# A change to a kernel

A Trainium2 kernel in raw Bass. Each change is traced through the code before it is run; then its result is given, and at the end why.

## The inputs

From the reference program:

~~~python
D_MODEL = 1024
BATCH = 1
SEQ = 512
DEPTH = 2
WINDOWS = (128, 512, 2048)
DILATIONS = (1, 4, 16)
N_GROUPS = 3
HEADS_PER_GROUP = 8
HEAD_DIM = 128
N_ATTN_HEADS = N_GROUPS * HEADS_PER_GROUP
ATTN_OUT_WIDTH = HEADS_PER_GROUP * HEAD_DIM
QKV_WIDTH = N_GROUPS * 3 * HEADS_PER_GROUP * HEAD_DIM
NUM_BUCKETS = 32
MAX_DISTANCE = 2048
LRU_WIDTH = D_MODEL
LRU_BLOCKS = 4
LRU_BLOCK_WIDTH = LRU_WIDTH // LRU_BLOCKS
LRU_CONV_WIDTH = 4
LRU_C = 8.0
D_FF = 3 * D_MODEL
FFN_CONV_WIDTH = 3
RMS_EPS = 1e-6
NEG_INF = -1e30
N_ATTN_LAYERS = (DEPTH + 1) // 2
N_LRU_LAYERS = DEPTH // 2
CHUNK = 64
Q_BLOCK = 128
N_MEM = 256
EPS = 1e-6
DA_HEADS = 4
DA_DIM = 64
DA_VDIM = 2 * DA_DIM
SB_HEADS = 4
SB_DIM = 64
MLA_HEADS = 4
MLA_NOPE = 64
MLA_ROPE = 32
MLA_V = 64
MLA_Q_RANK = 256
MLA_KV_RANK = 128
ROPE_THETA = 10000.0
MAX_DISTANCE_2 = 128
MEM_HEADS = 4
MEM_DIM = 64
D_FF_2 = 4 * D_MODEL
MIX_WIDTH = DA_HEADS * DA_VDIM + SB_HEADS * SB_DIM + MLA_HEADS * MLA_V
def setup_inputs(seed=0):
    out = dict(first_inputs(seed))
    for name, value in second_inputs(seed + 1).items():
        if name != "x":
            out[name + "_2"] = value
    return out
def setup_inputs(seed=0):
    import zlib
    import numpy as np
    out = dict(_drawn_inputs(seed))
    spreads = {}
    factors = {'lru_ga_b': 8.0,
     'lru_gx_b': 8.0,
     'rel_bias_2': 4.768,
     'mix_norm_g_2': 8.0,
     'da_q_norm_g_2': 8.0,
     'da_k_norm_g_2': 8.0,
     'da_lambda_2': 5.4,
     'da_subln_g_2': 8.0,
     'sb_out_g_2': 8.0,
     'mla_cq_norm_g_2': 8.0,
     'mla_ckv_norm_g_2': 8.0,
     'mla_q_norm_g_2': 8.0,
     'mla_k_norm_g_2': 8.0,
     'mla_out_g_2': 8.0,
     'memx_norm_g_2': 8.0,
     'mem_norm_g_2': 8.0,
     'mem_q_norm_g_2': 8.0,
     'mem_k_norm_g_2': 8.0,
     'ffn_norm_g_2': 6.582}
    for name, (base, spread) in spreads.items():
        noise = np.random.default_rng([zlib.crc32(name.encode()), seed]).standard_normal(out[name].shape)
        drawn = base * np.exp(spread * noise) if base else spread * noise
        out[name] = __import__('jax').numpy.asarray(drawn.astype(out[name].dtype))
    for name, factor in factors.items():
        out[name] = (out[name] * factor).astype(out[name].dtype)
    return out
~~~

## The kernel

This version passes the check below. Parts that the changes do not touch are left out, as marked.

~~~python
from contextlib import ExitStack, contextmanager
import numpy as np
import concourse.bass as bass
from concourse import mybir
F32 = mybir.dt.float32
F32R = mybir.dt.float32r
ACT = mybir.ActivationFunctionType
ALU = mybir.AluOpType
AX_X = mybir.AxisListType.X
P = 128
D = 1024
S = 512
KC = D // P
TT = S // P
# ... lines 15 to 62 left out
        self.turn = self.loops = 0
# ... lines 64 to 72 left out
        self.turn = (self.turn + 1) % len(self.scratch)
# ... lines 74 to 83 left out
        before, looped = dict(self.seen), dict(self.looped)
# ... lines 85 to 138 left out
def shape_constants():
# ... lines 140 to 150 left out
    freqs = np.float32(10000.0) ** (-np.arange(half, dtype=np.float32) / np.float32(half))
    ang = np.arange(S, dtype=np.float32)[None, :] * freqs[:, None]
    cos, sin = np.cos(ang), np.sin(ang)
    rope = np.zeros((P, 2, S), np.float32)
    rope[:SUB, 0] = 1.0
    rope[SUB:MLA_W, 0] = np.concatenate([cos, cos])
    rope[SUB:MLA_W, 1] = np.concatenate([sin, sin])
    turn = np.zeros((P, P), np.float32)
    for j in range(half):
        turn[SUB + half + j, SUB + j] = -1.0
        turn[SUB + j, SUB + half + j] = 1.0
    pos = np.arange(P)
# ... lines 163 to 173 stand in the diff
           [12 * P + part * 2 * P for part in range(3)] + [18 * P, 19 * P, 20 * P] +
# ... lines 175 to 181 stand in the diff
            ("lru_gx_b", 8), ("lru_lambda", 8), ("mix_norm_g_2", 16), ("memx_norm_g_2", 16), ("mem_norm_g_2", 16),
            ("ffn_norm_g_2", 16), ("da_subln_g_2", 2), ("mla_cq_norm_g_2", 4), ("mla_ckv_norm_g_2", 2)]
# ... lines 184 to 197 left out
def build_program(nc, t, out):
    with ExitStack() as ctx:
# ... lines 200 to 206 stand in the diff
            "gate_done xb_ready xb_hi xb_lo lam_act lam_dve gate_full r_done a_done w_mid w_done v_done mult_done b_mid scanned hs32 "
            "out_full out_act out_dve stored "
            "rope_in mem_in mn_ready mn_stored mn_in m_hi m_lo f2_full f2_copied f2_stored bias2_spread lam2_d lam2_a lam2_full bd_in bd_cut "
            "hn_sq hn_rstd hn_norm hn_hi hn_lo om_full po_full po_freed a_mid rot_full "
            "l_sum mla_norm mla_ln kr_in rope_done mla_sq l_abs l_done z_full a_exp sq32 ".split())
        sems = {n: ctx.enter_context(nc.semaphore(n)) for n in names}
        def sb(name, shape, dt=F32, c=ctx):
            return c.enter_context(nc.sbuf_tensor("s_" + name, shape, dt))
        bank = [ctx.enter_context(nc.psum_tensor(f"acc{n}", [P, S], F32)) for n in range(3)]
        wide = [ctx.enter_context(nc.psum_tensor(f"wide{n}", [P, 2 * S], F32)) for n in range(2)]
        misc = ctx.enter_context(nc.psum_tensor("misc", [P, S], F32))
# ... lines 218 to 221 left out
        h_lo = sb("h_lo", [P, KC, S], F32R)
        rstd = sb("rstd", [P, S])
# ... lines 224 to 230 stand in the diff
        w_lo = [sb(f"w_lo{n}", [P, KC, P], F32R) for n in range(RING_A)]
        ident, ones = square[:, IDENT, :], square[:, ONES, :]
# ... lines 233 to 247 left out
        stage = ExitStack()
# ... lines 249 to 256 left out
        sub = ExitStack()
        rows_in = sb("rows_in", [P, COL_TILES, P], F32, sub)
# ... lines 259 to 264 stand in the diff
        sub.close()
        sc = sb("sc", [P, TT, S + 2 * P], F32, stage)
        pt_hi = sb("pt_hi", [P, TT + 2, S], F32R, stage)
# ... lines 268 to 270 left out
        sub = ExitStack()
# ... lines 272 to 274 left out
        sub.close()
# ... lines 276 to 298 left out
        stage.close()
        stage = ExitStack()
        y2 = sb("y2", [P, KC, S], F32, stage)
        stage.close()
# ... lines 303 to 306 left out
        stage = ExitStack()
        raw_b = [sb("raw3", [P, KC, P], F32, stage), *raw]
        w_hi_b = [sb("w_hi3", [P, KC, P], F32R, stage), *w_hi]
        w_lo_b = [sb("w_lo3", [P, KC, P], F32R, stage), *w_lo]
        yo = sb("yo", [P, KC, S], F32, stage)
        mk_hi, mk_lo = (sb(n, [P, 2, N_MEM], F32R, stage) for n in ("mk_hi", "mk_lo"))
        mv_hi, mv_lo = (sb(n, [P, 2, N_MEM], F32R, stage) for n in ("mv_hi", "mv_lo"))
        tn = sb("tn", [P, 2, S], F32, stage)
        rs = sb("rs", [P, S], F32, stage)
        chunked = lambda ap: ap.rearrange("p k n -> p (k n)").rearrange("p (k n) -> p k n", k=KC)
        m_hi, m_lo = chunked(h_hi[:, 0:4, :]), chunked(h_lo[:, 0:4, :])
        mn = chunked(h_lo[:, 4:8, :].bitcast(F32))
        sub = ExitStack()
        ys_hi = sb("ys_hi", [P, KC, S], F32R, sub)
        sub.close()
        sub = ExitStack()
        qh, ql, kh, kl = (sb(n, [P, S], F32R, sub) for n in ("qh", "ql", "kh", "kl"))
        vh, vl = (sb(n, [P, TT, P], F32R, sub) for n in ("vh", "vl"))
        vt2, kr = (sb(n, [P, S], F32, sub) for n in ("vt2", "kr"))
        sd = sb("sd", [P, 2, TRI[TT]], F32, sub)
        ah, al = (sb(n, [P, TT, S], F32R, sub) for n in ("ah", "al"))
        od = sb("od", [P, S], F32, sub)
        rope = sb("rope", [P, 2, S], F32, sub)
        cmask = sb("cmask", [P, CHUNK], F32, sub)
        sm = sb("sm", [P, 24], F32, sub)
        part = ExitStack()
        bd = sb("bd", [P, 2 * HEADS_2, S], F32, part)
# ... lines 334 to 339 stand in the diff
        ckh, ckl = (sb(n, [P, S], F32R, sub) for n in ("ckh", "ckl"))
        sub.close()
# ... lines 342 to 345 left out
        sub = ExitStack()
# ... lines 347 to 352 left out
        sub = ExitStack()
# ... lines 354 to 357 left out
        sub = ExitStack()
# ... lines 359 to 378 left out
        def _(sp):
# ... lines 380 to 382 left out
            sp.dma_start(square[:, 0:2, :], t["c_square"][:, 0:2, :]).then_inc(sems["square_in"], 16)
# ... lines 384 to 386 left out
            sp.wait_ge(sems["zeroed"], count("zeroed"))
            for n, (rows, values) in enumerate(param_rows()):
                if n >= PARAMS_ACT:
                    sp.dma_start(rows, values).then_inc(sems["params_in"], 16)
            def unit(src, ready="unit_ready"):
                if past := count(ready, lag=3):
                    sp.wait_ge(sems[ready], past)
                dst = (raw if count.ring == "A" else raw_b)[count.slot()]
                sp.dma_start(dst[:], src).then_inc(sems[count.raw()], 16)
                count(count.raw(), 16)
                count.units += 1
            def part_unit(dst, src):
                if past := count("unit_ready", lag=3):
                    sp.wait_ge(sems["unit_ready"], past)
                sp.dma_start(dst, src).then_inc(sems[count.raw()], 16)
# ... lines 402 to 406 left out
            def bias_spread(h):
                row = b_dram.ap()[bass.ds(h, 1), 0:P * F_W].rearrange("a (p w) -> (a p) w", p=P)
                for g, (at, width) in enumerate([(0, F0_W), (F0_W, F1_W), (F0_W + F1_W, F1_W)]):
                    sp.dma_start(row[:, at:at + width],
                                 f_dram.ap()[bass.ds(g * HEADS + h, 1), at:at + width].broadcast_to([P, width])).then_inc(sems["bias_spread"], 16)
            def bias_out():
                sp.wait_ge(sems["f_stored"], count("f_stored", 16))
                bias_spread(0)
                bias_spread(1)
            def bias_out_2():
                sp.wait_ge(sems["f2_copied"], count("f2_copied", 2))
                sp.dma_start(f2_dram.ap(), f2_sb[:]).then_inc(sems["f2_stored"], 16)
                count("f2_stored", 16)
            def bias_spread_2(hm):
                if hm == 0:
                    sp.wait_ge(sems["f2_stored"], count("f2_stored", 0))
                sp.dma_start(b2_dram.ap()[hm, 0:P * F2_W].rearrange("(p w) -> p w", p=P),
                             bass.AP(tensor=f2_dram, offset=hm * F2_W, ap=[[0, P], [1, F2_W]])).then_inc(sems["bias2_spread"], 16)
                count("bias2_spread", 16)
# ... lines 426 to 432 stand in the diff
            def head(h, between=()):
# ... lines 434 to 438 left out
            with count.loop(HEADS - 2,
                            "raw_A0 raw_A1 raw_A2 unit_ready") as i:
                head(i + 1, {2 * RING_A: lambda: bias_spread(i + 2)})
# ... lines 442 to 445 left out
            def bias_tiles():
                for hm in range(2 * HEADS_2):
                    sp.dma_start(bd[:, hm, :], skewed(b2_dram.ap()[hm:hm + 1, :], P - 1, F2_W - 1, S)).then_inc(sems["bd_in"], 16)
                    count("bd_in", 16)
            def second_constants():
                sp.wait_ge(sems["bias2_spread"], count("bias2_spread", 0))
                sp.wait_ge(sems["hs32"], count("hs32", KC))
                bias_tiles()
                sp.dma_start(rope[:], t["c_rope"]).then_inc(sems["rope_in"], 16)
                sp.dma_start(cmask[:], t["c_chunks"][:, S - CHUNK:]).then_inc(sems["rope_in"], 16)
                count("rope_in", 32)
            def raw_left(n):
                if n < RING_A:
                    sp.wait_ge(sems["unit_ready"], count("unit_ready", 0, lag=RING_A - 1 - n))
# ... lines 460 to 564 left out
                pool.tensor_tensor(w_lo_of[w][:], raw[s][:], w_hi_of[w][:].bitcast(F32), ALU.subtract).then_inc(sems["unit_ready"], 1)
                pool.wait_ge(sems["unit_ready"], count("unit_ready"))
# ... lines 567 to 579 left out
                                   ALU.subtract).then_inc(sems["unit_ready"], 1)
                pool.wait_ge(sems["unit_ready"], count("unit_ready"))
# ... lines 582 to 588 left out
        def _(pe):
            count = Counts(pe)
            mm = nc.tensor.matmul
# ... lines 592 to 597 left out
                    pe.wait_ge(sems["misc_dve"], count("misc_dve"))
# ... lines 599 to 610 left out
                    pe.wait_ge(sems["acc_freed"], past)
# ... lines 612 to 619 left out
            def turn4(out, tiles, sem):
                for j, tile in enumerate(tiles):
                    args = (out[:, j * P:(j + 1) * P], tile, ident)
                    if j < len(tiles) - 1:
                        nc.tensor.transpose(*args)
                    else:
                        nc.tensor.transpose(*args).then_inc(sems[sem], 1)
                        count(sem)
            def stats():
                pe.wait_ge(sems["ss_ready"], count("ss_ready", KC))
                take_misc("act")
                mm(misc[:], ones, ss[:], start=True, stop=True).then_inc(sems["stat_full"], 1)
                count("stat_full")
            pe.wait_ge(sems["zeroed"], count("zeroed", 4))
            pe.wait_ge(sems["f_in"], count("f_in", 32))
            for n, (a, b) in enumerate([(0, S), (S, 2 * S), (2 * S, F_W)]):
                o = wide[n // 2][0:GROUPS * HEADS, (n % 2) * S:(n % 2) * S + b - a]
                mm(o, table[:, :], hot[:, a:b], start=True, stop=True).then_inc(sems["f_full"], 1)
                count("f_full")
            pe.wait_ge(sems["square_in"], count("square_in", 16))
            for c in range(KC):
                if c % (KC // 2) == 0:
                    pe.wait_ge(sems[f"x_in{c // 4}"], 16)
                if past := count("x_ready", lag=2):
                    pe.wait_ge(sems["x_ready"], past)
                turn4(bank[c % 2], [x_in[:, j, c * P:(c + 1) * P] for j in range(TT)], "t_done")
            n_dma = sum((1 + (at % P + rows - 1) // P) for at, rows, _, copies in COLS.values())
            pe.wait_ge(sems["params_in"], count("params_in", 16 * n_dma))
            if past := count("x_ready", 0):
                pe.wait_ge(sems["x_ready"], past)
            for c in range(COL_TILES):
                if past := count("cols_in", lag=2):
                    pe.wait_ge(sems["cols_in"], past)
                nc.tensor.transpose(bank[c % 2][:, 0:P], rows_in[:, c, :], ident).then_inc(sems["t_done"], 1)
                count("t_done")
            if past := count("cols_in", 0):
                pe.wait_ge(sems["cols_in"], past)
            pe.wait_ge(sems["lam2_d"], count("lam2_d"))
            count("po_freed")
# ... lines 659 to 665 stand in the diff
                    count("f2_full")
            def memory_turns(chunks):
                for c in chunks:
# ... lines 669 to 672 left out
                    turn4(wide[c % 2], [mem_in[:, j, c * P:(c + 1) * P] for j in range(2)], "t_done")
            def memory_stats():
                pe.wait_ge(sems["mn_ready"], count("mn_ready", 0))
                pe.wait_ge(sems["ss_ready"], count("ss_ready", KC))
                take_misc("act")
                mm(misc[:, 0:N_MEM], ones, ss[:, 0:N_MEM], start=True, stop=True).then_inc(sems["stat_full"], 1)
                count("stat_full")
            def scores(c):
                if past := count("wide_freed", lag=2):
                    pe.wait_ge(sems["wide_freed"], past)
# ... lines 683 to 691 left out
                    pe.wait_ge(sems["acc_freed"], past)
                turn4(misc, [vt[:, g, j * P:(j + 1) * P] for j in range(TT)], "v_turned")
            def turn_p(c):
                pe.wait_ge(sems["p_ready"], count("p_ready"))
                if past := count("wide_freed", lag=2):
                    pe.wait_ge(sems["wide_freed"], past)
# ... lines 698 to 701 left out
                    pe.wait_ge(sems["wide_freed"], past)
# ... lines 703 to 731 left out
                                pe.wait_ge(sems["unit_ready"], count("unit_ready"))
# ... lines 733 to 747 left out
                    pe.wait_ge(sems["po_freed"], count("po_freed", 0))
# ... lines 749 to 770 left out
                pe.wait_ge(sems["unit_ready"], count("unit_ready"))
                pe.wait_ge(sems["acc_freed"], count("acc_freed", lag=count.banks))
# ... lines 773 to 779 left out
                        pe.wait_ge(sems["o_lo"], count("o_lo"))
# ... lines 781 to 799 left out
                pe.wait_ge(sems["ss_ready"], count("ss_ready", KC - 1))
# ... lines 801 to 803 left out
                mm(misc[:], ones, sq[:, (KC - 1) % 2, :], start=False, stop=True, skip_group_check=True).then_inc(sems["ss_ready"], 1)
# ... lines 805 to 809 left out
                    pe.wait_ge(sems["acc_freed"], count("acc_freed", lag=count.banks))
# ... lines 811 to 823 left out
                    pe.wait_ge(sems["acc_freed"], count("acc_freed", lag=count.banks))
# ... lines 825 to 841 left out
                    pe.wait_ge(sems["acc_freed"], count("acc_freed", lag=count.banks))
# ... lines 843 to 852 left out
                    pe.wait_ge(sems["o_lo"], count("o_lo"))
# ... lines 854 to 859 left out
                    pe.wait_ge(sems["o_lo"], count("o_lo"))
# ... lines 861 to 911 left out
            def layer(i):
                half = lambda m: slice(SUB * m, SUB * (m + 1))
                def product(o, terms, sem="acc_full"):
# ... lines 915 to 917 left out
                    pe.wait_ge(sems["unit_ready"], count("unit_ready"))
                    if past := count("acc_freed", lag=count.banks):
                        pe.wait_ge(sems["acc_freed"], past)
# ... lines 921 to 930 left out
                        pe.wait_ge(sems["wide_freed"], past)
                    count.w += 1
                    return wb[(count.w - 1) % 4]
                def head_sum(which, rows=P, n=S, parts=1, first=0, squared="hn_sq"):
                    pe.wait_ge(sems[squared], count(squared, parts))
                    take_misc("act")
                    for p in range(parts):
                        args = (misc[0:rows, 0:n], square[0:rows, which, 0:rows], sq[0:rows, first + p, 0:n])
# ... lines 939 to 941 left out
                            mm(*args, start=p == 0, stop=True).then_inc(sems["stat_full"], 1)
# ... lines 943 to 946 left out
                        pe.wait_ge(sems["acc_freed"], past)
# ... lines 948 to 950 left out
                        pe.wait_ge(sems["po_freed"], past)
                    if past := count("wide_freed", 0, lag=later):
                        pe.wait_ge(sems["wide_freed"], past)
# ... lines 954 to 959 left out
                def da_scores(q):
                    w = (q + 1) * P
                    o, r = (next_wide(), next_wide()), slice(q * P, w)
                    for n, (a, b) in enumerate(((qh, kh), (qh, kl), (ql, kh))):
                        for m in range(2):
                            args = (o[m][:, 0:w], a[half(m), r], b[half(m), 0:w])
# ... lines 966 to 971 left out
                    pe.wait_ge(sems["p_ready"], count("p_ready"))
# ... lines 973 to 1007 left out
                        pe.wait_ge(sems["unit_ready"], count("unit_ready"))
                        if n < 2:
                            pe.wait_ge(sems["acc_freed"], count("acc_freed", lag=count.banks))
                        else:
                            count("acc_freed")
                            pe.wait_ge(sems["po_freed"], count("po_freed", 0))
# ... lines 1014 to 1037 left out
                def sb_scores(m, j):
                    z, r = next_wide(), slice(j * P, S)
                    kw = dict(stop=False, skip_group_check=True)
                    mm(z[:, 0:S - j * P], kh[half(m), j * P:(j + 1) * P], qh[half(m), r], start=True, **kw)
                    mm(z[:, 0:S - j * P], kh[half(m), j * P:(j + 1) * P], ql[half(m), r], start=False, **kw)
                    mm(z[:, 0:P], ident, square[:, FORBID, :], start=False, **kw)
                    mm(z[:, 0:S - j * P], kl[half(m), j * P:(j + 1) * P], qh[half(m), r], start=False,
                       **kw).then_inc(sems["wide_full"], 1)
                    count("wide_full")
# ... lines 1047 to 1062 stand in the diff
                    first()
                    sb_later(z0)
# ... lines 1065 to 1074 left out
                def memory_kv(n):
                    unit_of(m_hi, m_lo, N_MEM, (lambda k: pe.wait_ge(sems["m_lo"], count("m_lo"))) if n == 0 else None)
# ... lines 1077 to 1095 left out
                    pe.wait_ge(sems["kr_in"], count("kr_in"))
                    take_misc("dve")
                    mm(misc[0:MLA_W, :], square[0:MLA_W, TURN, 0:MLA_W], tn[0:MLA_W, 1, :], start=True,
                       stop=True).then_inc(sems["rot_full"], 1)
# ... lines 1100 to 1109 left out
                    pe.wait_ge(sems["unit_ready"], count("unit_ready", 2))
# ... lines 1111 to 1120 left out
                        pe.wait_ge(sems["acc_freed"], past)
# ... lines 1122 to 1127 left out
                        pe.wait_ge(sems["acc_freed"], past)
# ... lines 1129 to 1134 left out
                        pe.wait_ge(sems["acc_freed"], past)
                    mm(bank[count.bank()][0:MLA_W, :], square[0:MLA_W, ONES, 0:MLA_W], sq[0:MLA_W, 1, :], start=True,
                       stop=True).then_inc(sems["acc_full"], 1)
# ... lines 1138 to 1140 left out
                        pe.wait_ge(sems["acc_freed"], past)
                    o = bank[count.bank()][0:MLA_W, :]
                    mm(o, square[0:MLA_W, IDENT, 0:MLA_W], sd[0:MLA_W, 1, 0:S], start=True, stop=False)
                    mm(o, square[0:MLA_W, TURN, 0:MLA_W], vt2[0:MLA_W, :], start=False, stop=True).then_inc(sems["acc_full"], 1)
# ... lines 1145 to 1148 left out
                def mla_scores(h):
                    pe.wait_ge(sems["hn_lo"], count("hn_lo", 2))
                    (q_hi2, q_lo2), (k_hi2, k_lo2) = mla_q[h % 2], mla_k[h % 2]
                    for q in range(TT):
# ... lines 1153 to 1157 left out
                        mm(o[:, 0:w], q_lo2[:, r], k_hi2[:, 0:w], start=False, stop=True,
                           skip_group_check=True).then_inc(sems["wide_full"], 1)
# ... lines 1160 to 1167 left out
                        pe.wait_ge(sems["po_freed"], past)
                    if past := count("wide_freed", 0, lag=lag):
                        pe.wait_ge(sems["wide_freed"], past)
# ... lines 1171 to 1201 left out
                    pe.wait_ge(sems["unit_ready"], count("unit_ready"))
                    if past := count("acc_freed", lag=count.banks):
                        pe.wait_ge(sems["acc_freed"], past)
# ... lines 1205 to 1211 left out
                            pe.wait_ge(sems["o_lo"], count("o_lo"))
# ... lines 1213 to 1215 left out
                pe.wait_ge(sems["o_lo"], count("o_lo"))
# ... lines 1217 to 1241 left out
                            pe.wait_ge(sems["po_freed"], past)
                    else:
                        pe.wait_ge(sems["o_lo"], count("o_lo"))
                    pe.wait_ge(sems["wide_freed"], count("wide_freed", 0, lag=later))
# ... lines 1246 to 1266 left out
                        pe.wait_ge(sems["acc_freed"], past)
# ... lines 1268 to 1270 left out
                pe.wait_ge(sems["unit_ready"], count("unit_ready"))
# ... lines 1272 to 1275 left out
                pe.wait_ge(sems["o_lo"], count("o_lo"))
                for n in range(2):
                    mem_out(count.slot(), pair[n], n, 1)
                for u in range(2):
                    if u:
                        pe.wait_ge(sems["unit_ready"], count("unit_ready"))
# ... lines 1282 to 1294 left out
                with count.loop(D_FF_2 // D - 1,
                                "acc_freed acc_full hid_lo unit_ready") as b:
# ... lines 1297 to 1305 stand in the diff
            for c in range(KC):
                if c >= 4:
                    pe.wait_ge(sems["out_act"], c - 3)
                if c == KC - 1:
                    pe.wait_ge(sems["acc_freed"], count("acc_freed", 0))
                turn4(wb[c % 4], [x[:, c, j * P:(j + 1) * P] for j in range(TT)], "out_full")
        @block.scalar
        def _(act):
# ... lines 1314 to 1316 left out
            def split(loads=1):
                if past := count("acc_full", 0):
                    act.wait_ge(sems["acc_full"], past)
# ... lines 1320 to 1322 left out
                fn(dst[:], src[:], ACT.Copy).then_inc(sems["hi_split"], 1)
# ... lines 1324 to 1328 left out
                act.wait_ge(sems["acc_full"], count("acc_full"))
# ... lines 1330 to 1333 left out
                    act.wait_ge(sems["acc_freed"], past)
            def stats(full="stat_full", new=1):
                act.wait_ge(sems[full], count(full, new))
                fn(rstd[:], misc[:], ACT.Ln, bias=eps[:, 0:1], scale=1.0 / D).then_inc(sems["misc_act"], 1)
                act.wait_ge(sems["misc_act"], count("misc_act"))
# ... lines 1339 to 1342 left out
                    act.wait_ge(sems["ss_ready"], past)
# ... lines 1344 to 1346 left out
            def next_h(gain):
                for c in range(KC):
                    act.wait_ge(sems["x_ready"], count("x_ready"))
                    fn(h_hi[:, c, :], x[:, c, :], ACT.Copy, scale=gain(c)).then_inc(sems["h_hi"], 1)
# ... lines 1351 to 1355 left out
            act.wait_ge(sems["zeroed"], count("zeroed", 4))
            for n, (rows, values) in enumerate(param_rows()):
                if n < PARAMS_ACT:
                    act.dma_start(rows, values).then_inc(sems["params_in"], 16)
            for _ in range(AHEAD):
                split()
            act.wait_ge(sems["cols_in"], count("cols_in", COL_TILES))
            next_h(lambda c: col("norm_mix_pre", c))
            split()
            act.wait_ge(sems["po_freed"], count("po_freed"))
# ... lines 1366 to 1368 left out
            act.wait_ge(sems["acc_full"], 1)
            split()
            stats()
            def memory_squares(chunks):
                for c in chunks:
                    act.wait_ge(sems["mn_ready"], count("mn_ready"))
                    act.wait_ge(sems["ss_ready"], count("ss_ready", lag=2))
# ... lines 1376 to 1378 left out
            def memory_rstd():
                act.wait_ge(sems["stat_full"], count("stat_full"))
                fn(mem_rstd[:], misc[:, 0:N_MEM], ACT.Ln, bias=eps[:, 0:1], scale=1.0 / D).then_inc(sems["misc_act"], 1)
# ... lines 1382 to 1387 stand in the diff
                count("mn_stored", 16)
            qscale = DH ** -0.5
            def bias_load(h):
                row = b_dram.ap()[bass.ds(h, 1), :]
                act.dma_start(bias[:, 0:B0_W], skewed(row, 4 * (P - 1), F_W - 4, B0_W)).then_inc(sems["bias_in"], 16)
                count("bias_in", 16)
                for n in range(2):
                    at = B0_W + n * P
                    act.dma_start(bias[:, at:at + P], skewed(row, F0_W + n * F1_W + P - 1, F_W - 1, P)).then_inc(sems["bias_in"], 16)
                    count("bias_in", 16)
            def turn_v(g):
                act.wait_ge(sems["v_turned"], count("v_turned"))
                fn(v_hi[:, g, :], misc[:], ACT.Copy).then_inc(sems["v_hi"], 1)
                act.wait_ge(sems["v_hi"], count("v_hi"))
            def rest(j):
                if j == 0:
                    turn_v(2)
                elif j <= TT:
                    act.wait_ge(sems["wide_full"], count("wide_full"))
                    c = j - 1
                    fn(pt_hi[:, :, c * P:(c + 1) * P], wide[c % 2][:, 0:6 * P].rearrange("p (k q) -> p k q", k=6),
                       ACT.Copy).then_inc(sems["pt_hi"], 1)
                    act.wait_ge(sems["pt_hi"], count("pt_hi"))
            def beside_first(j):
                if j in (3, 4):
# ... lines 1413 to 1418 stand in the diff
                        if j >= 2:
                            split()
# ... lines 1421 to 1426 left out
                    fn(dst, tmp[:, j % 2, :], ACT.Copy, scale=qscale if j % 2 == 0 else 1.0).then_inc(sems["hi_ready"], 1)
# ... lines 1428 to 1430 left out
                    elif j == 3:
                        act.wait_ge(sems["bias_spread"], count("bias_spread", 96))
                        bias_load(0)
                output()
                for c in range(TT):
                    count("wide_full")
                    act.wait_ge(sems["nmax_ready"], count("nmax_ready"))
# ... lines 1438 to 1447 left out
            def later_head(i):
                head(False)
                act.wait_ge(sems["bias_spread"], count("bias_spread", 48))
# ... lines 1451 to 1458 left out
                    fn(h_hi[:, c, :], attn_o[:, c, :], ACT.Copy).then_inc(sems["o_hi"], 1)
                    act.wait_ge(sems["o_hi"], count("o_hi"))
# ... lines 1461 to 1467 left out
            act.wait_ge(sems["misc_dve"], count("misc_dve", (GROUPS + 1) * HEADS))
# ... lines 1469 to 1551 left out
                        act.wait_ge(sems["acc_full"], acc_full0 + LRU_OUTS.index((kind, n)) + 1)
# ... lines 1553 to 1584 left out
                    act.wait_ge(sems["acc_freed"], acc_freed0 + LRU_OUTS.index(("y", j)) + 1)
# ... lines 1586 to 1652 left out
            def layer(i):
# ... lines 1654 to 1730 left out
                for h in range(HEADS_2):
# ... lines 1732 to 1743 left out
                    if h < HEADS_2 - 1:
                        head_square(tn[:, 1, :], part=1)
# ... lines 1746 to 1752 left out
                        sb_hi(0)
                        sb_hi(1)
# ... lines 1755 to 1760 stand in the diff
                        act.wait_ge(sems["wide_full"], count("wide_full"))
                        fn(sd[:, 0, w], next_wide()[:, 0:S - j * P], ACT.Abs).then_inc(sems["l_abs"], 1)
                        act.wait_ge(sems["l_abs"], count("l_abs"))
                        fn(sd[:, 0, w], sd[:, 0, w], ACT.Exp, scale=-1.0).then_inc(sems["l_abs"], 1)
# ... lines 1765 to 1770 stand in the diff
                        act.wait_ge(sems["z_full"], count("z_full"))
                        fn(sd[:, 1, w], wb[(count.w - TT + n) % 4][:, 0:S - j * P], ACT.Exp).then_inc(sems["a_exp"], 1)
                        act.wait_ge(sems["a_exp"], count("a_exp"))
                        fn(ah[:, j, j * P:], sd[:, 1, w], ACT.Copy).then_inc(sems["pt_hi"], 1)
                        act.wait_ge(sems["pt_hi"], count("pt_hi"))
# ... lines 1776 to 1786 left out
                def memory_in():
                    act.dma_start(mn, mn_dram.ap().rearrange("p (k n) -> p k n", k=KC)).then_inc(sems["mn_in"], 16)
                    count("mn_in", 16)
                def memory_split():
                    if past := count("mn_in", 0):
                        act.wait_ge(sems["mn_in"], past)
                    for c in range(KC):
                        fn(m_hi[:, c, :], mn[:, c, :], ACT.Copy, scale=gain("mem_norm_g_2", KC, c)).then_inc(sems["m_hi"], 1)
                        act.wait_ge(sems["m_hi"], count("m_hi"))
# ... lines 1796 to 1985 left out
                with count.loop(D_FF_2 // D - 1,
                                "acc_freed acc_full hi_split hid_hi hid_lo raw_B0 raw_B1 raw_B2 raw_B3 sq32") as b:
# ... lines 1988 to 1993 left out
            if past := count("misc_dve", 0):
# ... lines 1995 to 2001 stand in the diff
            for c in range(OUT_ACT):
                act.wait_ge(sems["out_full"], count("out_full"))
                fn(out_sb[:, :, c * P:(c + 1) * P], wb[c % 4].rearrange("p (t f) -> p t f", t=TT), ACT.Copy).then_inc(sems["out_act"], 1)
                act.wait_ge(sems["out_act"], count("out_act"))
        @block.vector
        def _(dve):
# ... lines 2008 to 2015 left out
            def add_square():
                dve.wait_ge(sems["sq_ready"], count("sq_ready"))
                src = sq[:, count.squares % 2, :]
                if count.squares % KC == 0:
                    nc.vector.tensor_copy(ss[:], src).then_inc(sems["ss_ready"], 1)
                else:
                    dve.wait_ge(sems["ss_ready"], count("ss_ready", 0))
                    tt(ss[:], ss[:], src, ALU.add).then_inc(sems["ss_ready"], 1)
                count("ss_ready")
                count.squares += 1
            def next_lo(c, gain):
                dve.wait_ge(sems["h_hi"], count("h_hi"))
                stt(h_lo[:, c, :], x[:, c, :], gain(c), h_hi[:, c, :].bitcast(F32), ALU.mult, ALU.subtract).then_inc(sems["h_lo"], 1)
# ... lines 2029 to 2416 left out
            def layer(i):
# ... lines 2418 to 2504 left out
                for h in range(HEADS_2):
# ... lines 2506 to 2519 left out
                    else:
# ... lines 2521 to 2532 stand in the diff
                        tt(al[:, j, j * P:], sd[:, 1, LSTART[j]:LSTART[j + 1]],
                           ah[:, j, j * P:].bitcast(F32), ALU.subtract).then_inc(sems["wide_freed"], 1)
                        count("wide_freed")
                def sb_heads(first, second, third, fourth):
# ... lines 2537 to 2541 left out
                    take_output(slice(0, SUB))
# ... lines 2543 to 2549 left out
                def memory_lo():
                    dve.wait_ge(sems["mn_in"], count("mn_in", 16))
                    for c in range(KC):
                        dve.wait_ge(sems["m_hi"], count("m_hi"))
                        stt(m_lo[:, c, :], mn[:, c, :], gain("mem_norm_g_2", KC, c), m_hi[:, c, :].bitcast(F32),
                            ALU.mult, ALU.subtract).then_inc(sems["m_lo"], 1)
                        dve.wait_ge(sems["m_lo"], count("m_lo"))
# ... lines 2557 to 2644 left out
                def mla_norm(pair):
# ... lines 2646 to 2753 left out
                def hid(n):
                    dve.wait_ge(sems["hid_hi"], count("hid_hi"))
                    tt(hid2_lo[:, n, :], hd2[:, n % 2, :], hid2_hi[:, n, :].bitcast(F32), ALU.subtract).then_inc(sems["hid_lo"], 1)
# ... lines 2757 to 2778 left out
                ff_block(0, True)
            count.second_ring()
# ... lines 2781 to 2787 stand in the diff
            for c in range(OUT_ACT, KC):
                dve.wait_ge(sems["out_full"], c + 1)
# ... lines 2790 to 2792 left out
def launch_inputs(inputs):
    arrays = {k: np.ascontiguousarray(v) for k, v in inputs.items()}
# ... lines 2795 to 2806 left out
~~~

## The check

Each version is built for the chip and then run in the instruction-level simulator with its race detector on. The run must end, and the outputs must be finite and agree with the reference within bounds. A version can fail by a data race, a semaphore race, a deadlock, NaN or inf, wrong values, a read of memory that it has not written, or a refusal by the build. The simulator fills memory that was never written with NaN and refuses most reads of bytes that still belong to an earlier tile. The race detector takes semaphore waits and drains, with what follows from them, as order. Queue order serves between TensorE's matmuls and transposes, except in the row-tile case below; on another engine it does not order a compute instruction's write after an earlier compute instruction's read, whatever the distance. It also counts as data races, when nothing orders them, two engines on one PSUM bank and 32-partition quadrant, reads included; two matmuls from different row tiles of one tiling mode into one bank and quadrant; and two Pool instructions in which different Q7 cores both read or both write the same 16 partitions, the cores being counted from each operand's start partition. A wait on an engine's compute instruction covers its earlier compute instructions. Most reads of SBUF or PSUM bytes last written under another tensor's name are refused, padding included.

## Change 1, to the kernel above

~~~diff
--- before.py
+++ after.py
@@ -163,11 +163,10 @@
     ones = np.ones((P, P), np.float32)
     halves = (pos[:, None] // SUB == pos[None, :] // SUB).astype(np.float32)
     later = -(pos[:, None] >= pos[None, :]).astype(np.float32)
-    earlier = (pos[:, None] < pos[None, :]).astype(np.float32)
     forbid = np.where(pos[:, None] < pos[None, :], 0.0, NEG).astype(np.float32)
     chunks = np.zeros((P, S), np.float32)
     chunks[:CHUNK, S - CHUNK:] = NEG
-    square = np.stack([np.eye(P, dtype=np.float32), ones, halves, turn, later, -ones, earlier, forbid], axis=1)
+    square = np.stack([np.eye(P, dtype=np.float32), ones, halves, turn, forbid, later, -ones], axis=1)
     return {"c_hot": hot, "c_hot2": hot2, "c_rope": rope, "c_square": square, "c_chunks": chunks}
 TRI = (0, P, 3 * P, 6 * P, 10 * P)
 UNITS_2 = ([part * 4 * P + h * P for h in range(HEADS_2) for part in range(3)] +
@@ -175,7 +174,8 @@
            [12 * P + part * 2 * P + P for part in range(3)] + [IN_COLS - P])
 LSTART = (0, 4 * P, 7 * P, 9 * P, 10 * P)
 UNITS_LAYER = 4 + len(UNITS_2) + 2 + KC + 2 + 2 + 2 * (D_FF_2 // P)
-IDENT, ONES, HALVES, TURN, LATER, MINUS, EARLIER, FORBID = range(8)
+IDENT, ONES, HALVES, TURN, FORBID, LATER, MINUS = range(7)
+KEPT = FORBID + 1
 def plan_columns():
     wide = [("norm_mix_pre", 16), ("norm_mix_post", 16), ("norm_ffn_pre", 16), ("norm_ffn_post", 16),
             ("ffn_conv_w", 288), ("ffn_conv_b", 96), ("lru_conv_w", 32), ("lru_conv_b", 8), ("lru_ga_b", 8),
@@ -200,7 +200,7 @@
         names = (
             [f"raw_A{n}" for n in range(RING_A)] + [f"raw_B{n}" for n in range(RING_B)] +
             "hi_split unit_ready ffn_ready acc_full acc_freed misc_act misc_dve "
-            "consts_in square_in f_in x_in0 x_in1 params_in zeroed t_done x_ready cols_in f_full f_copied f_stored bias_spread bias_in "
+            "consts_in sums_ready l_hi l_lo square_in f_in x_in0 x_in1 params_in zeroed t_done x_ready cols_in f_full f_copied f_stored bias_spread bias_in "
             "h_hi h_lo sq_ready ss_ready stat_full rstd_ready res_mid "
             "hi_ready lo_ready v_turned v_hi wide_full wide_freed s_mid nmax_ready exp_done recip p_ready pt_hi pv_full "
             "o_hi o_lo conv_begun conv_mid conv_done gelu_done hid32 hid_hi hid_lo "
@@ -224,7 +224,8 @@
         sq = sb("sq", [P, 2, S])
         ss = sb("ss", [P, S])
         cols = sb("cols", [P, COL_TILES * P])
-        square = sb("square", [P, 8, P])
+        square = sb("square", [P, KEPT, P])
+        sums_r = sb("sums_r", [P, 2, P], F32R)
         eps = sb("eps", [P, 1])
         raw = [sb(f"raw{n}", [P, KC, P]) for n in range(RING_A)]
         w_hi = [sb(f"w_hi{n}", [P, KC, P], F32R) for n in range(RING_A)]
@@ -259,6 +260,7 @@
         hot = sb("hot", [BUCKETS + 1, F_W], F32, sub)
         table = sb("table", [BUCKETS + 1, GROUPS * HEADS], F32, sub)
         f_sb = sb("f_sb", [GROUPS * HEADS, F_W], F32, sub)
+        sums = sb("sums", [P, 2, P], F32, sub)
         hot2 = sb("hot2", [BUCKETS + 1, F2_W], F32, sub)
         table2 = sb("table2", [BUCKETS + 1, 2 * HEADS_2], F32, sub)
         f2_sb = sb("f2_sb", [2 * HEADS_2, F2_W], F32, sub)
@@ -334,6 +336,9 @@
         part.close()
         part = ExitStack()
         ys_lo = sb("ys_lo", [P, KC, S], F32R, part)
+        part.close()
+        part = ExitStack()
+        l_hi, l_lo = (sb(n, [P, TRI[TT]], F32R, part) for n in ("l_hi", "l_lo"))
         part.close()
         cq = sb("cq", [P, 3, S], F32, sub)
         cqh, cql = (sb(n, [P, 2, S], F32R, sub) for n in ("cqh", "cql"))
@@ -426,7 +431,8 @@
             def constants():
                 sp.wait_ge(sems["f_copied"], count("f_copied", 3))
                 sp.dma_start(f_dram.ap(), f_sb[:]).then_inc(sems["f_stored"], 16)
-                sp.dma_start(square[:, 2:, :], t["c_square"][:, 2:, :]).then_inc(sems["consts_in"], 16)
+                sp.dma_start(square[:, 2:, :], t["c_square"][:, 2:KEPT, :]).then_inc(sems["consts_in"], 16)
+                sp.dma_start(sums[:], t["c_square"][:, LATER:MINUS + 1, :]).then_inc(sems["consts_in"], 16)
                 sp.dma_start(hot2[:], t["c_hot2"]).then_inc(sems["consts_in"], 16)
                 sp.dma_start(table2[0:BUCKETS, :], t["rel_bias_2"]).then_inc(sems["consts_in"], 16)
                 sp.dma_start(mem_in[:], t["mem_2"].rearrange("b (t p) d -> p (b t) d", p=P)).then_inc(sems["mem_in"], 16)
@@ -659,7 +665,7 @@
             mm(po[:, 0:4], square[0:SUB, ONES, :], lam4[0:SUB, 0, :], start=True, stop=True).then_inc(sems["lam2_full"], 1)
             count("lam2_full")
             def second_table():
-                pe.wait_ge(sems["consts_in"], count("consts_in", 48))
+                pe.wait_ge(sems["consts_in"], count("consts_in", 64))
                 pe.wait_ge(sems["f_copied"], count("f_copied", 3))
                 for n, (a, b) in enumerate([(0, S), (S, F2_W)]):
                     mm(wide[n][0:2 * HEADS_2, S:S + b - a], table2[:, :], hot2[:, a:b], start=True, stop=True).then_inc(sems["f2_full"], 1)
@@ -1047,16 +1053,17 @@
                     return z
                 def sb_later(zs):
                     for j in reversed(range(TT)):
-                        pe.wait_ge(sems["l_sum"], count("l_sum"))
+                        pe.wait_ge(sems["l_lo"], count("l_lo"))
+                        kw = dict(start=False, skip_group_check=True)
                         for j2 in reversed(range(j, TT)):
-                            args = (zs[j][:, (j2 - j) * P:S - j * P], square[:, LATER if j2 == j else MINUS, :],
-                                    sd[:, 0, LSTART[j2]:LSTART[j2 + 1]])
-                            kw = dict(start=False, stop=j2 == j, skip_group_check=True)
+                            w, o = slice(LSTART[j2], LSTART[j2 + 1]), zs[j][:, (j2 - j) * P:S - j * P]
+                            summed = sums_r[:, 0 if j2 == j else 1, :]
+                            mm(o, summed, l_hi[:, w], stop=False, **kw)
                             if j2 == j:
-                                mm(*args, **kw).then_inc(sems["z_full"], 1)
+                                mm(o, summed, l_lo[:, w], stop=True, **kw).then_inc(sems["z_full"], 1)
                                 count("z_full")
                             else:
-                                mm(*args, **kw)
+                                mm(o, summed, l_lo[:, w], stop=False, **kw)
                 def sb_heads(first, second, third, fourth):
                     pe.wait_ge(sems["hn_lo"], count("hn_lo", 2))
                     z0 = {j: sb_scores(0, j) for j in reversed(range(TT))}
@@ -1297,9 +1304,10 @@
                     ff_block(b)
             count.second_ring()
             count.w = 0
+            pe.wait_ge(sems["sums_ready"], count("sums_ready"))
             with count.loop(LAYERS,
                             "mla_sq acc_freed acc_full h_lo hid_lo hn_lo hn_sq m_lo misc_act misc_dve kr_in o_lo om_full "
-                            "l_sum p_ready po_freed po_full rot_full ss_ready stat_full unit_ready v_turned wide_freed "
+                            "l_lo p_ready po_freed po_full rot_full ss_ready stat_full unit_ready v_turned wide_freed "
                             "wide_full z_full") as i:
                 layer(i)
             pe.wait_ge(sems["acc_freed"], count("acc_freed", 0, lag=1))
@@ -1382,6 +1390,10 @@
                 act.wait_ge(sems["misc_act"], count("misc_act"))
                 fn(mem_rstd[:], mem_rstd[:], ACT.Exp, scale=-0.5).then_inc(sems["rstd_ready"], 1)
                 act.wait_ge(sems["rstd_ready"], count("rstd_ready"))
+            def later_sums():
+                act.wait_ge(sems["consts_in"], count("consts_in", 64))
+                fn(sums_r[:], sums[:], ACT.Copy).then_inc(sems["sums_ready"], 1)
+                act.wait_ge(sems["sums_ready"], count("sums_ready"))
             def memory_store():
                 act.wait_ge(sems["mn_ready"], count("mn_ready", KC))
                 act.dma_start(mn_dram.ap(), mn0[:].rearrange("p k n -> p (k n)")).then_inc(sems["mn_stored"], 16)
@@ -1413,6 +1425,7 @@
                     memory_squares(range(4 * (j - 3), 4 * (j - 2)))
                 elif j == 5:
                     memory_rstd()
+                    later_sums()
             def head(first):
                 for j in range(6):
                     if first:
@@ -1755,6 +1768,11 @@
                     output(new=False)
                     last_head()
                 output()
+                def softplus_hi(j):
+                    w = slice(LSTART[j], LSTART[j + 1])
+                    act.wait_ge(sems["l_sum"], count("l_sum"))
+                    fn(l_hi[:, w], sd[:, 0, w], ACT.Copy).then_inc(sems["l_hi"], 1)
+                    act.wait_ge(sems["l_hi"], count("l_hi"))
                 def sb_softplus():
                     for j in reversed(range(TT)):
                         w = slice(LSTART[j], LSTART[j + 1])
@@ -1765,6 +1783,9 @@
                         act.wait_ge(sems["l_abs"], count("l_abs"))
                         fn(sd[:, 0, w], sd[:, 0, w], ACT.Ln, bias=1.0).then_inc(sems["l_done"], 1)
                         act.wait_ge(sems["l_done"], count("l_done"))
+                        if j < TT - 1:
+                            softplus_hi(j + 1)
+                    softplus_hi(0)
                 def sb_weights():
                     for n, j in enumerate(reversed(range(TT))):
                         w = slice(LSTART[j], LSTART[j + 1])
@@ -1995,7 +2016,7 @@
                 act.wait_ge(sems["misc_dve"], past)
             with count.loop(LAYERS,
                             "mla_sq a_exp acc_freed acc_full exp_done h_hi hi_split hid_hi hid_lo hn_hi hn_norm hn_rstd "
-                            "hn_sq kr_in l_abs l_done m_hi misc_act mla_ln mn_in nmax_ready o_hi om_full po_freed pt_hi raw_B0 "
+                            "hn_sq kr_in l_abs l_done l_hi l_sum m_hi misc_act mla_ln mn_in nmax_ready o_hi om_full po_freed pt_hi raw_B0 "
                             "raw_B1 raw_B2 raw_B3 rope_done rstd_ready sq32 sq_ready ss_ready stat_full v_hi v_turned "
                             "wide_full z_full") as i:
                 layer(i)
@@ -2521,12 +2542,20 @@
                         sb_lo(0)
                         sb_lo(1)
                     last_head()
+                def softplus_lo(j):
+                    w = slice(LSTART[j], LSTART[j + 1])
+                    dve.wait_ge(sems["l_hi"], count("l_hi"))
+                    tt(l_lo[:, w], sd[:, 0, w], l_hi[:, w].bitcast(F32), ALU.subtract).then_inc(sems["l_lo"], 1)
+                    count("l_lo")
                 def sb_softplus():
                     for j in reversed(range(TT)):
                         w = slice(LSTART[j], LSTART[j + 1])
                         dve.wait_ge(sems["l_done"], count("l_done"))
                         stt(sd[:, 0, w], next_wide()[:, 0:S - j * P], 0.0, sd[:, 0, w], ALU.max, ALU.add).then_inc(sems["l_sum"], 1)
-                        count("l_sum")
+                        dve.wait_ge(sems["l_sum"], count("l_sum"))
+                        if j < TT - 1:
+                            softplus_lo(j + 1)
+                    softplus_lo(0)
                 def sb_weights():
                     for j in reversed(range(TT)):
                         dve.wait_ge(sems["pt_hi"], count("pt_hi"))
@@ -2781,7 +2810,7 @@
             count.w = 0
             with count.loop(LAYERS,
                             "mla_sq a_mid acc_freed acc_full bd_cut bd_in exp_done h_hi h_lo hid_hi hid_lo hn_hi hn_lo hn_norm "
-                            "hn_rstd kr_in l_done l_sum m_hi m_lo misc_dve mla_norm mn_in nmax_ready o_hi o_lo "
+                            "hn_rstd kr_in l_done l_hi l_lo l_sum m_hi m_lo misc_dve mla_norm mn_in nmax_ready o_hi o_lo "
                             "p_ready po_freed po_full pt_hi recip rope_done rot_full rstd_ready sq_ready ss_ready v_hi "
                             "wide_freed wide_full") as i:
                 layer(i)
~~~

### Trace

1. The hunks, in order.
 - `shape_constants`: `earlier` goes; `c_square` becomes 7 planes, order IDENT, ONES, HALVES, TURN, FORBID, LATER, MINUS.
 - Index constants: `range(7)`, `KEPT = FORBID + 1` = 5.
 - Semaphores `sums_ready`, `l_hi`, `l_lo` are added.
 - `square` shrinks to [P, 5, P]; new persistent `sums_r` [P, 2, P] F32R.
 - New `sums` [P, 2, P] F32 in the early `sub`, ahead of `hot2`, `table2`, `f2_sb`.
 - New `part` with `l_hi, l_lo` [P, 1280] F32R, closed before `cq`.
 - SP `constants`: `square[:, 2:]` takes planes 2 to 4; one more DMA fills `sums`.
 - PE `second_table`: the `consts_in` wait goes from 48 to 64.
 - PE `sb_later`: one F32 product per `j2` becomes two F32R products, over `l_hi` and `l_lo`.
 - PE: a wait on `sums_ready` before the layer loop; `l_sum` becomes `l_lo` in the loop list.
 - ACT: `later_sums`, called at `j == 5` of the first head.
 - ACT `softplus_hi` and DVE `softplus_lo`, run one tile behind `sb_softplus`; loop lists extended.

2. Constants. FORBID is now index 4 and `square` has planes 0 to 4, so `square[:, FORBID, :]` is in bounds. `c_square[:, 2:KEPT, :]` has three planes, as `square[:, 2:, :]` does. `c_square[:, LATER:MINUS + 1, :]` is planes 5 and 6, two planes into `sums`, so `sums_r[:, 0]` is LATER and `sums_r[:, 1]` is MINUS. That matches `0 if j2 == j else 1`. `EARLIER` has no use in the printed lines.

3. Count of `consts_in`. The DMAs are `square`, `sums`, `hot2`, `table2`: 4 × 16 = 64. PE and ACT both wait for the full 64, which by the Trainium skill's DMA page is the value that means all data landed. `mem_in` has its own semaphore. Closed.

4. Does a later tenant spoil `sums` before ACT reads it? `sums` lies in the early `sub`, after `rows_in`, `hot`, `table`, `f_sb`; after `sub.close()` come `sc` (4 × 768 × 4 = 12288 bytes) and `pt_hi` (6 × 512 × 4 = 12288 bytes). `hot` and `f_sb` each have F_W columns, between 1024 and 1536, so `sums` is at or beyond roughly 11 KiB plus `table`, near the end of `sc` or in `pt_hi`. The printed writer of `pt_hi` is ACT itself, in `rest(j)` for j from 1, after its own `act.wait_ge(sems["sums_ready"], ...)`. For `sc`, scores of the first head need the split q and k of its tiles; the exact place of the `beside_first(j)` call is left out. No fault is shown here.

5. `later_sums` on ACT: SBUF F32 to SBUF F32R by Copy, the form `w_hi` and `h_hi` also take. The values are 0 and −1, so rounding to F32R loses nothing. PE waits for `sums_ready` once, ahead of the loop; `sums_r` is persistent and never rewritten. Closed.

6. `sb_later` arithmetic. For j = 3 only j2 = 3: output columns 0:128, `l_hi[:, 1152:1280]`, width 128. For j = 1, j2 = 3, 2, 1: outputs 256:384, 128:384, 0:384; sources of width 128, 256, 384. For j = 0, j2 = 0: output 0:512 against `l_hi[:, 0:512]`. Widths agree and each output stays within one 2 KiB bank. Both operands are F32R. `start=False` adds to the scores, whose first product started the bank over columns 0:S − j·P. `z_full` sits on the last product. The sum over `l_hi` and `l_lo` restores `sd[:, 0, w]`.

7. Handshake. DVE increments `l_sum` for j = 3, waits on it, then j = 2 is summed, then `softplus_lo(3)` waits `l_hi` 1. ACT: `Abs`, `Exp`, `Ln` for j = 3; the same for j = 2, then `softplus_hi(3)` waits `l_sum` 1. DVE gives `l_sum` 1 after `l_done` for j = 3; no cycle. Last: `softplus_hi(0)` waits `l_sum` 4, `softplus_lo(0)` waits `l_hi` 4. Four of each per call. PE waits `l_lo` 1 to 4 in the order j = 3, 2, 1, 0. The loop lists gained `l_hi` and `l_sum` on ACT, `l_hi` and `l_lo` on DVE, `l_lo` on PE. Closed.

8. Reuse of `l_hi` and `l_lo` between heads. ACT's next `softplus_hi` comes after `sb_weights` of the earlier head if the four tiles' `z_full` were awaited there, which covers the PE reads. The next `sd` writes have the same dependence. The loop order inside `sb_heads` is partly left out; nothing contrary is printed.

9. Who else owns the bytes of `l_hi` and `l_lo`? They take 2 × 5120 = 10240 bytes from the offset at which `part` opens, and `part.close()` gives the offset back. `bd` and `ys_lo` (16384 bytes each) start there too, and so does `cq`, [P, 3, S] F32, 6144 bytes, followed by `cqh` (4096, bytes 6144 to 10240), `cql`, `ckh`, `ckl`. So `l_hi` at 0 to 5120 lies on `cq`, and `l_lo` at 5120 to 10240 lies on the end of `cq` and all of `cqh`.

10. Is `bd` dead when `l_hi` is first written? `bd` holds the bias of the differential heads, whose units come first in `UNITS_2`. The stick-breaking heads come after them. No conflict is shown. `ys_lo` pairs with `ys_hi`, whose own bytes lie where `qh` and its neighbours live, so it belongs to a phase outside the heads.

11. Is `cq` dead while `l_hi` is in use? The unit order answers: after the differential heads come `[12 * P + part * 2 * P ...]` (first stick-breaking pair), then `[18 * P, 19 * P, 20 * P]`, then `[12 * P + part * 2 * P + P ...]` (second pair), then `[IN_COLS - P]`. Units 18P to 20P are the three latent columns, two of query rank 256 and one of key-value rank 128: the three planes of `cq`. They are projected between the pairs. Only three `bank` accumulators exist and each product waits on `acc_freed` with `lag=count.banks`, so the three must be evacuated before the second pair's q, k and v can all be made. Their home from there is `cq`, or `cqh` and its neighbours if already normalised.

12. The latent values must last until the two up-projection units, which follow `len(UNITS_2)` in `UNITS_LAYER` (`+ 2`). The second pair's `sb_softplus` necessarily runs after its own q and k, so after `cq` was filled. It then writes `l_hi[:, w]` and `l_lo[:, w]` over bytes 0 to 10240: all of `cq`, and all of `cqh` if that was written. The later read of `cq` or `cqh` meets bytes last written as `l_hi` or `l_lo`. The evacuating lines are left out, so the destination rests on the shape and names.

13. Can the clash appear as a race first? The fillers `first` to `fourth` run inside `sb_heads`; a write of `cq` after `l_hi` and before a `z_full` wait would be unordered against PE's read in `sb_later`. That hinges on unprinted order. On the second pair, ACT's `l_hi` write follows a wait on DVE's `l_sum`, so an evacuation on ACT or DVE is largely ordered before it; what remains is the stale-name read.

14. Weighing. Counts, widths, dtypes and handshakes close. The overlay of `l_hi`, `l_lo` on `cq`, `cqh` does not close: the unit order makes their lifetimes cross on every schedule. A refused read of the latent bytes (or of `l_hi` bytes now under `cq`) is forecast, with a data race on the same bytes as the next likeliest form.

Verdict before the run: it reads memory that it has not written, or goes out of bounds (chance of passing: 25 in 100).

### Result

The version failed with a data race.

~~~text
RaceCondition: Single-core race (core 0)
WRITE(s_cq) without proper synchronization with prior op READ(s_l_hi) which is PE instruction #7640, but this WRITE is only synchronized with PE instructions through #7625.
Prior Instruction I-7211 :  PE Matmult out=[dt.float32@wide1_set+768:[[1024, 128], [1, 256]]] in=[dt.float32r@s_l_hi_set+896:[[1280, 128], [1, 256]], dt.float32r@s_sums_r_set+128:[[256, 128], [1, 128]]] start_tensor_calc=False stop_tensor_calc=False tile_size=(128, 128) tile_position=(0, 0) 
Current Instruction I-20038 : DVE TensorTensor wait:S[acc_full]>=R[DVE_wait1] out=[dt.float32@s_cq_set+512:[[1536, 128], [1, 512]]] in=[dt.float32@acc0_set:[[512, 128], [1, 512]], dt.float32@s_rstd_set:[[512, 128], [1, 512]]] op=AluOpType.mult  update:S[acc_freed]++1
~~~

## Trying a fix

Steps 9 and 13 found it. Plane 1 of cq (floats 512 to 1023) shares bytes with l_hi[:, 896:1152], tile j2 = 2. DVE's TensorTensor I-20038 writes it, ordered only through PE #7625, while PE's Matmult I-7211, #7640, reads it.

~~~diff
--- before.py
+++ after.py
@@ -338,7 +338,5 @@
         ys_lo = sb("ys_lo", [P, KC, S], F32R, part)
         part.close()
-        part = ExitStack()
-        l_hi, l_lo = (sb(n, [P, TRI[TT]], F32R, part) for n in ("l_hi", "l_lo"))
-        part.close()
+        l_hi, l_lo = (sd[:, n, :].bitcast(F32R) for n in (1, 0))
         cq = sb("cq", [P, 3, S], F32, sub)
         cqh, cql = (sb(n, [P, 2, S], F32R, sub) for n in ("cqh", "cql"))
@@ -1788,7 +1786,7 @@
                     softplus_hi(0)
                 def sb_weights():
+                    act.wait_ge(sems["z_full"], count("z_full", TT))
                     for n, j in enumerate(reversed(range(TT))):
                         w = slice(LSTART[j], LSTART[j + 1])
-                        act.wait_ge(sems["z_full"], count("z_full"))
                         fn(sd[:, 1, w], wb[(count.w - TT + n) % 4][:, 0:S - j * P], ACT.Exp).then_inc(sems["a_exp"], 1)
                         act.wait_ge(sems["a_exp"], count("a_exp"))
~~~

The halves move into sd, clear of cq and cqh, with no added space. l_lo replaces the sum in place after l_hi is awaited; l_hi takes plane 1, idle until the weights. Waiting for all four z_full keeps Exp off l_hi, and PE needs no freed bank for them. The risk is a left-out filler that uses sd[:, 1] in that window, or a refusal of the F32R view. Passing is more likely than not. Chance of passing: 73 in 100.

The patched version was refused by the build.

~~~text
DOES NOT COMPILE: [INTERNAL_ERROR] [NCC_INLA001] Unhandled exception with message: === BIR verification failed ===
Reason: Instruction output is consumed by FP32r matmult I-7188 but is not rounded to FP32r
Instruction: I-13086
Opcode: Activation
Instruction Source: (Activation: I-13086)Source Kernel "kernel:"File "kernel.py",line 1721
Output index: 0
Argument AP:
Access Pattern: [[2560,128],[1,128]]
Offset: 0
Memory Location: {s_sd}@SB<0,176448>(128x10240)#Internal DebugInfo: <s_sd||[128, 2, 1280]>
[cut]
~~~

### A second try, on top of the first

The build stopped before any run, so the first cause stands untested; the patch fell short. The message names Activation I-13086, whose output is s_sd at offset 0, step 2560, and says it feeds FP32r matmult I-7188 unrounded; the rest is cut. sb_later reads plane 0 of s_sd as F32R, while sb_softplus writes that plane as F32 through Abs, Exp and Ln. The later F32R write through a view did not satisfy the verifier, which names the location s_sd. The first try's bitcast set it off. A repair needs F32R tensors of their own name on those dead bytes; change 1 itself was built with l_hi over F32 tensors. Closing sd and allocating l_lo, then l_hi, fills its 2 × 5120 bytes exactly, plane 0 first. The wait for all four z_full stays.

~~~diff
--- before.py
+++ after.py
@@ -326,5 +326,8 @@
         vh, vl = (sb(n, [P, TT, P], F32R, sub) for n in ("vh", "vl"))
         vt2, kr = (sb(n, [P, S], F32, sub) for n in ("vt2", "kr"))
-        sd = sb("sd", [P, 2, TRI[TT]], F32, sub)
+        part = ExitStack()
+        sd = sb("sd", [P, 2, TRI[TT]], F32, part)
+        part.close()
+        l_lo, l_hi = (sb(n, [P, TRI[TT]], F32R, sub) for n in ("l_lo", "l_hi"))
         ah, al = (sb(n, [P, TT, S], F32R, sub) for n in ("ah", "al"))
         od = sb("od", [P, S], F32, sub)
@@ -338,5 +341,4 @@
         ys_lo = sb("ys_lo", [P, KC, S], F32R, part)
         part.close()
-        l_hi, l_lo = (sd[:, n, :].bitcast(F32R) for n in (1, 0))
         cq = sb("cq", [P, 3, S], F32, sub)
         cqh, cql = (sb(n, [P, 2, S], F32R, sub) for n in ("cqh", "cql"))
~~~

Each F32R product of the sums now reads a tensor that only F32R writers fill, and the layout after sd is unchanged. Each l_lo tile replaces a sum that both its readers have finished with; Exp writes plane 1 under s_sd after all four z_full, so no read meets another name's bytes. Risks are a left-out filler touching sd between softplus and weights, and a refusal of the exact overlay. Both look smaller than the chance of passing. Chance of passing: 76 in 100.

The patched version passed the check.

The pass confirms that `l_hi` and `l_lo` off `cq` cure the race; the patched version was not run on a chip. The second try sets `sb_softplus` beside I-13086, but that instruction writes 128 columns at offset 0, which no `sb_softplus` tile does (j = 0 is 512 wide), so a left-out line writes it. Nor had both readers of a sum finished when `l_lo` replaces it: ACT's Copy has, by the wait on `l_hi`, while the other reader is DVE's subtraction itself, which writes `l_lo` in place. Waiting for four `z_full`, untested alone, gives up Exp's overlap with the later sums. That no filler touches `sd` was assumed about left-out lines.

## Why change 1 failed

A wait on `acc_full` covers the product that raised it and PE's earlier instructions, not the sums issued after it. In PE's `sb_heads`, `first()` precedes `sb_later(z0)`, so likely a latent product issued there is evacuated while the sums still run. The numbers of the message fit: by its operands the read is the first product of j = 0, j2 = 2, the fifteenth of the call (2 + 4 + 6 for j = 3, 2, 1, then the third of j = 0), and DVE is ordered only through the PE instruction 15 places earlier. Before the change the sums read `sd`, which shares no bytes with `cq`.

The build adds a rule, by its message: an Activation's output that an FP32r matmult consumes has to be rounded to FP32r, and here an Activation that writes the same location as F32 is refused.

A chip can be harmed: the bytes are the same, and the Trainium skill's architecture page calls unsynchronised access to the same memory a real hazard (not run).

The trace in hindsight. Steps 9 to 11 found the overlay, and step 13 asked about the race that the message reports, but it was closed with "an evacuation on ACT or DVE is largely ordered before it". That considered the order of ACT's `l_hi` write against an evacuation, not PE's read of `l_hi` before DVE's write of `cq`.

Step 12 put the harm on the second pair's writes over latent values, and step 14 ranked a refused read first, with a data race only as the next likeliest form. DVE's loop list has no `z_full`, so DVE does not wait for the end of the sums directly. It can learn of it through `pt_hi` in `sb_weights`, or through a product that PE issues after the sums. An evacuation into `cq` before either is unordered, and the check met that first.

The stale read of step 12 was not reached. In the patched version `l_hi` and `l_lo` no longer lie on `cq` or `cqh`, so that form is absent; they lie on `sd`, where the wait for all four `z_full` holds back Exp's writes.

To carry over. When new scratch is overlaid on a buffer that another engine fills as filler work, check for each such write which semaphore proves that the last TensorE read of the scratch has ended; a wait on an earlier product's `acc_full` does not cover matmuls issued after it.
